# A change to a kernel

A Trainium2 kernel in raw Bass for eight cores. Each change is traced through the code before it is run; then its result is given, and at the end why.

## The inputs

From the reference program:

~~~python
D_MODEL = 1024
BATCH = 4
SEQ = 4096
DEPTH = 1
N_Q_HEADS = 16
N_KV_HEADS = 4
HEAD_DIM = 64
Q_WIDTH = N_Q_HEADS * HEAD_DIM
KV_WIDTH = N_KV_HEADS * HEAD_DIM
WINDOW = 128
BLOCK = 128
GMLP_WIDTH = 1024
GMLP_GROUPS = 8
GMLP_GROUP_DIM = GMLP_WIDTH // GMLP_GROUPS
CHUNK = 128
D_FF = 4 * D_MODEL
LN_EPS = 1e-5
DEEPNORM_ALPHA = (2 * DEPTH) ** 0.25
DEEPNORM_BETA = (8 * DEPTH) ** -0.25
IN_SPLITS = (Q_WIDTH, KV_WIDTH, KV_WIDTH, 2 * GMLP_WIDTH, D_MODEL, D_MODEL)
IN_WIDTH = sum(IN_SPLITS)
kernel_name = "hybrid_swa_gmlp_gated_deepnorm"
def setup_inputs(seed: int = 0) -> dict:
    key = jax.random.key(seed)
    ks = jax.random.split(key, 18)
    f32 = jnp.float32
    L = DEPTH
    def nrm(k, shape, s):
        return jax.random.normal(k, shape, f32) * s
    return {
        "x": jax.random.normal(ks[0], (BATCH, SEQ, D_MODEL), f32),
        "w_in": nrm(ks[1], (L, D_MODEL, IN_WIDTH), D_MODEL ** -0.5),
        "b_in": nrm(ks[2], (L, IN_WIDTH), 0.02),
        "attn_sinks": nrm(ks[3], (L, N_Q_HEADS), 0.5),
        "gmlp_ln_g": 1.0 + nrm(ks[4], (L, GMLP_WIDTH), 0.05),
        "gmlp_ln_b": nrm(ks[5], (L, GMLP_WIDTH), 0.02),
        "gmlp_w_s": nrm(ks[6], (L, GMLP_GROUPS, CHUNK, CHUNK), CHUNK ** -0.5),
        "gmlp_b_s": 1.0 + nrm(ks[7], (L, GMLP_GROUPS, CHUNK), 0.1),
        "w_branch_attn": nrm(ks[8], (L, Q_WIDTH, D_MODEL), Q_WIDTH ** -0.5),
        "w_branch_gmlp": nrm(ks[9], (L, GMLP_WIDTH, D_MODEL), GMLP_WIDTH ** -0.5),
        "w_out": nrm(ks[10], (L, D_MODEL, D_MODEL), DEEPNORM_BETA * D_MODEL ** -0.5),
        "ln1_g": 1.0 + nrm(ks[11], (L, D_MODEL), 0.05),
        "ln1_b": nrm(ks[12], (L, D_MODEL), 0.02),
        "w_up": nrm(ks[13], (L, D_MODEL, D_FF), D_MODEL ** -0.5),
        "w_down": nrm(ks[14], (L, D_FF, D_MODEL), DEEPNORM_BETA * D_FF ** -0.5),
        "ln2_g": 1.0 + nrm(ks[15], (L, D_MODEL), 0.05),
        "ln2_b": nrm(ks[16], (L, D_MODEL), 0.02),
    }
~~~

## The kernel

This version passes the check below. Parts that the changes do not touch are left out, as marked.

~~~python
import contextlib
import numpy as np
import concourse.bass as bass
import concourse.mybir as mybir
from concourse.bass_utils import run_bass_kernel_spmd
F32 = mybir.dt.float32
BF16 = mybir.dt.bfloat16
AF = mybir.ActivationFunctionType
ALU = mybir.AluOpType
AX = mybir.AxisListType
D = 1024
SEQ = 4096
BATCH = 4
NCORES = 8
TOK = 2048
NB = 8
G = NB * 128
NG = TOK // G
NSLOT = 6
ALPHA = 2.0 ** 0.25
EPS = 1e-5
IN_W = 5632
DFF = 4096
NEG = -1.0e30
class Buf:
    __slots__ = ("name", "last_w", "readers")
    def __init__(self, name):
        self.name = name
        self.last_w = None
        self.readers = []
class Op:
    __slots__ = ("eng", "fn", "deps", "dma", "chan", "ndma", "signal", "ev_sem", "ev_val")
    def __init__(self, eng, fn, dma, chan, ndma):
        self.eng = eng
        self.fn = fn
        self.deps = set()
        self.dma = dma
        self.chan = chan
        self.ndma = ndma
        self.signal = False
        self.ev_sem = None
        self.ev_val = None
ENGS = ("pe", "act", "dve", "pool", "sp")
class Prog:
    def __init__(self, nc, same_engine_sync=True):
        self.nc = nc
        self.ops = {e: [] for e in ENGS}
        self.same_engine_sync = same_engine_sync
    def op(self, eng, fn, reads=(), writes=(), dma=False, chan=None, ndma=1):
        o = Op(eng, fn, dma, chan, ndma)
        for b in reads:
            if b.last_w is not None:
                o.deps.add(b.last_w)
        for b in writes:
            if b.last_w is not None:
                o.deps.add(b.last_w)
            for r in b.readers:
                o.deps.add(r)
        for b in reads:
            b.readers.append(o)
        for b in writes:
            b.last_w = o
            b.readers = []
        o.deps.discard(o)
        if dma:
            if chan is None:
                chan = (list(writes) + list(reads))[0]
            o.chan = chan
        self.ops[eng].append(o)
        return o
    @staticmethod
    def alias_after(new_bufs, old_bufs):
        acc = []
        for b in old_bufs:
            if b.last_w is not None:
                acc.append(b.last_w)
            acc += b.readers
        for nb in new_bufs:
            nb.readers = nb.readers + acc
    def build(self, final_waits=()):
# ... lines 81 to 106 left out
        with contextlib.ExitStack() as st:
            esem = {e: st.enter_context(nc.semaphore("s_" + e)) for e in ENGS if e != "sp"}
            csem = {id(c): st.enter_context(nc.semaphore("c_%d" % i)) for i, c in enumerate(chans)}
# ... lines 110 to 147 left out
            def _(eng):
                run("pe", eng)
            @block.scalar
            def _(eng):
                run("act", eng)
            @block.vector
            def _(eng):
                run("dve", eng)
            @block.gpsimd
            def _(eng):
                run("pool", eng)
            @block.sync
            def _(eng):
                run("sp", eng, tail=final_waits)
def build_program():
    nc = bass.Bass("TRN2", target_bir_lowering=False)
    def din(name, shape):
        return nc.dram_tensor(name, list(shape), F32, kind="ExternalInput").ap()
# ... lines 166 to 173 left out
    bcol_d = din("bcol", [128, 52])
    brow_d = din("brow", [128, 256])
    bzv_d = din("bzv", [128, 1024])
# ... lines 177 to 184 left out
    y_d = nc.dram_tensor("y", [TOK, D], F32, kind="ExternalOutput").ap()
    w_in_v = w_in_d.rearrange("(k p) n -> p k n", p=128)
# ... lines 187 to 191 left out
    xT_v = xT_d.rearrange("(k p) t -> p k t", p=128)
    with contextlib.ExitStack() as st:
        def sb(name, shape, dt=F32):
            return st.enter_context(nc.sbuf_tensor(name, list(shape), dt))
        P = Prog(nc)
        xT = sb("xT_s", [128, 8, G + 128], BF16)
        reg1 = sb("reg1", [128, 8192], F32)
# ... lines 199 to 201 left out
        VW = 66
        KD = 4 * (G + 128)
        regK = sb("regK", [128, KD + (NB + 1) * 4 * VW], BF16)
        ring = [sb("ring%d" % i, [128, 4096], BF16) for i in range(NSLOT)]
# ... lines 206 to 211 left out
        bcol = sb("bcol_s", [128, 52])
        hgate = sb("hgate", [128, 16])
        brow = sb("brow_s", [128, 256])
# ... lines 215 to 219 left out
        NST = 4
# ... lines 221 to 224 left out
        ps = st.enter_context(nc.psum_tensor("ps", [128, 8, 512], F32))
# ... lines 226 to 236 left out
        kdT = regK[:, 0:KD].rearrange("p (h t) -> p h t", h=4)
        Vaug = regK[:, KD:].rearrange("p (b h w) -> p b h w", b=NB + 1, h=4)
        rK32 = regK[:, 0:6144].bitcast(F32)
        xres = [rK32[:, i * 1024:(i + 1) * 1024] for i in range(3)]
        bzv = rK32[:, 0:1024]
        B_ps = [Buf("ps%d" % i) for i in range(8)]
        B_h = [Buf("h%d" % i) for i in range(12)]
        B_ring = [[Buf("ring%d" % i)] for i in range(NSLOT)]
# ... lines 245 to 250 left out
        C = {n: Buf(n) for n in ("bcol", "hgate", "brow", "ident", "sinks", "wsT", "tril", "Cg", "wsTb", "masks", "mhalf", "ones")}
        def h2(i):
            return scr[:, i:i + 2, :].rearrange("p a n -> p (a n)"), [B_h[i], B_h[i + 1]]
        def h1(i):
            return scr[:, i, :], [B_h[i]]
        cyc = {}
        def rot(name, n):
            v = cyc.get(name, 0)
            cyc[name] = (v + 1) % n
            return v
        pool = {"banks": list(range(8)), "i": 0}
        def set_banks(banks):
            pool["banks"] = banks
            pool["i"] = 0
        def bank():
            b = pool["banks"][pool["i"] % len(pool["banks"])]
            pool["i"] += 1
            return b
        def bank2():
            while pool["banks"][pool["i"] % len(pool["banks"])] % 2:
                pool["i"] += 1
            b = bank()
            bank()
            return b
        def flat2(b):
            return ps[:, b:b + 2, :].rearrange("p b n -> p (b n)")
        def tt(out, in0, in1, op, R, W, eng="dve"):
            return P.op(eng, lambda e: e.tensor_tensor(out=out, in0=in0, in1=in1, op=op), reads=R, writes=W)
        def stt(out, in0, scalar, in1, op0, op1, R, W):
            return P.op("dve", lambda e: e.scalar_tensor_tensor(out=out, in0=in0, scalar=scalar, in1=in1, op0=op0, op1=op1),
                        reads=R, writes=W)
        def ts(out, in0, s1, op0, R, W, s2=None, op1=None):
            if op1 is None:
                return P.op("dve", lambda e: e.tensor_scalar(out=out, in0=in0, scalar1=s1, scalar2=None, op0=op0), reads=R, writes=W)
            return P.op("dve", lambda e: e.tensor_scalar(out=out, in0=in0, scalar1=s1, scalar2=s2, op0=op0, op1=op1), reads=R, writes=W)
        def act(out, in_, func, R, W, bias=0.0, scale=1.0):
            return P.op("act", lambda e: e.activation(out=out, in_=in_, func=func, bias=bias, scale=scale), reads=R, writes=W)
        def cp(out, in_, R, W):
            return P.op("dve", lambda e: e.tensor_copy(out=out, in_=in_), reads=R, writes=W)
        def ld(dst, src, W, after=()):
            o = P.op("sp", lambda e: e.dma_start(out=dst, in_=src), writes=W, dma=True)
            o.deps.update(after)
            return o
        def mm8(out, lhs, rhs, R, W):
            pairs = [(lhs(k), rhs(k)) for k in range(8)]
            def f(e):
                r = None
                for k, (a, b) in enumerate(pairs):
                    r = e.matmul(out, lhsT=a, rhs=b, start=(k == 0), stop=(k == 7))
                return r
            return P.op("pe", f, reads=R, writes=W)
        def cols(view, c0):
            return lambda e, s: [e.dma_start(out=s[:, :].rearrange("p (k n) -> p k n", k=8), in_=view[:, :, c0:c0 + 512])], 1
        def pair(vA, cA, vB, cB):
            def f(e, s):
                dA = s[:, 0:2048].rearrange("p (k n) -> p k n", k=8)
                dB = s[:, 2048:4096].rearrange("p (k n) -> p k n", k=8)
                return [e.dma_start(out=dA, in_=vA[:, :, cA:cA + 256]), e.dma_start(out=dB, in_=vB[:, :, cB:cB + 256])]
            return f, 2
        def down(f0):
            return lambda e, s: [e.dma_start(out=s[:, :].rearrange("p (f n) -> p f n", f=4), in_=w_down_v[:, f0:f0 + 4, :])], 1
# ... lines 312 to 324 left out
        def ring_pump():
            while rs["free"] and rs["next"] < len(stream):
                cid, (loader, ndma) = stream[rs["next"]]
                rs["next"] += 1
                s = rs["free"].pop(0)
                rs["where"][cid] = s
                new = Buf("ringn")
                Prog.alias_after([new], B_ring[s])
                B_ring[s] = [new]
                P.op("pool", (lambda loader, s: lambda e: loader(e, ring[s]))(loader, s), writes=[new], dma=True, ndma=ndma,
                     chan=ring_chan[s])
        ring_chan = [Buf("ringc%d" % i) for i in range(NSLOT)]
        def acquire(cid):
            ring_pump()
            s = rs["where"][cid]
            return ring[s], B_ring[s]
        def w8(cid):
            s, b = acquire(cid)
            return s[:, :].rearrange("p (k n) -> p k n", k=8), b
        def w8p(cid, hf):
            s, b = acquire(cid)
            return s[:, hf * 2048:(hf + 1) * 2048].rearrange("p (k n) -> p k n", k=8), b
        def release(cid):
            s = rs["where"].pop(cid)
            rs["free"].append(s)
            ring_pump()
        B_x = {"h": [Buf("xh")], 0: [Buf("x0_%d" % i) for i in range(4)], 1: [Buf("x1")]}
        def load_x(g, part):
            lo, hi = {"h": (0, 128), 0: (128, 640), 1: (640, 1152)}[part]
            P.op("pool", lambda e: [e.dma_start(out=xT[:, :, lo:hi], in_=xT_v[:, :, g * G + lo:g * G + hi])],
                 writes=B_x[part], dma=True, ndma=1, chan=B_x[part][0])
        ld(bcol[:], bcol_d[:, :], [C["bcol"]])
        B_bzv = Buf("bzv")
        B_cst = Buf("cst")
        r3f = reg3[:].rearrange("p h e t -> p (h e t)").bitcast(F32)
        rs["where"][(0, "zv", 0)] = 0
        rs["where"][(0, "zv", 1)] = 1
        rs["free"] = rs["free"][2:]
        rs["next"] = 2
        B_ring[0] = [Buf("r0_%d" % i) for i in range(4)]
        B_ring[1] = [Buf("r1_%d" % i) for i in range(4)]
        B_x[1] = [Buf("x1_%d" % i) for i in range(4)]
        def first_x(th, kp):
            lo, k0, k1 = 128 + th * 512, 2 * kp, 2 * kp + 2
            P.op("pool", lambda e: e.dma_start(out=xT[:, k0:k1, lo:lo + 512], in_=xT_v[:, k0:k1, lo:lo + 512]),
                 writes=[B_x[th][kp]], dma=True)
        def first_w(s, kp):
            k0, k1 = 2 * kp, 2 * kp + 2
            P.op("pool", lambda e: e.dma_start(out=ring[s][:, k0 * 512:k1 * 512].rearrange("p (k n) -> p k n", k=2),
                                               in_=w_in_v[:, k0:k1, 2560 + s * 512:3072 + s * 512]),
                 writes=[B_ring[s][kp]], dma=True)
        for kp in range(4):
            first_x(0, kp)
            first_w(0, kp)
        for kp in range(4):
            first_w(1, kp)
        for kp in range(4):
            first_x(1, kp)
        ring_pump()
        load_x(0, "h")
        P.op("dve", lambda e: e.memset(mhalf[:], -0.5), writes=[C["mhalf"]])
        ts(hgate[:], bcol[:, 16:32], 0.5, ALU.mult, [C["bcol"]], [C["hgate"]])
        t01, t2, idf = r3f[:, 0:1024], r3f[:, 1024:1152], r3f[:, 1152:1280]
        ones = r3f[:, 1280:1344].bitcast(BF16)
        def load_consts(after):
            ld(t01, wsT_d.rearrange("p g t -> p (g t)"), [B_cst], after)
            ld(t2, trilT_d[:, :], [B_cst])
            ld(idf, ident_d[:, :], [B_cst])
            ld(Cg[:].rearrange("p g t -> p (g t)"), bs_d[:, :], [C["Cg"]])
            ld(brow[:], brow_d[:, :], [C["brow"]])
            ld(masks[:, 0, :], amask_d[:, :], [C["masks"]])
            ld(masks[:, 1, :], amask0_d[:, :], [C["masks"]])
            ld(sinks[:], sinks_d[:, :], [C["sinks"]])
        def prepare_consts():
            tt(wsTb[:], t01.rearrange("p (g t) -> p g t", g=8), t2.unsqueeze(1).broadcast_to([128, 8, 128]), ALU.mult,
               [B_cst], [C["wsTb"]])
            cp(identb[:], idf, [B_cst], [C["ident"]])
            P.op("dve", lambda e: e.memset(ones, 1.0), writes=[C["ones"]])
        def spatial_bias():
            b = bank2()
            def fC(e):
                e.matmul(ps[:, b, :], lhsT=ones, rhs=wsTb[:, 0:4, :].rearrange("p g t -> p (g t)"), start=True, stop=True)
                return e.matmul(ps[:, b + 1, :], lhsT=ones, rhs=wsTb[:, 4:8, :].rearrange("p g t -> p (g t)"), start=True, stop=True)
            P.op("pe", fC, reads=[C["ones"], C["wsTb"]], writes=[B_ps[b], B_ps[b + 1]])
            for gi in range(8):
                stt(Cg[:, gi, :], ps[:, b + gi // 4, (gi % 4) * 128:(gi % 4 + 1) * 128], bcol[:, 40 + gi:41 + gi], Cg[:, gi, :],
                    ALU.mult, ALU.add, [B_ps[b + gi // 4], C["bcol"], C["Cg"]], [C["Cg"]])
            ts(negsink[:], sinks[:], -1.0, ALU.mult, [C["sinks"]], [C["sinks"]])
            P.op("dve", lambda e: e.tensor_reduce(out=negsk4[:], in_=negsink[:].rearrange("p (h j) -> p h j", h=4), axis=AX.X, op=ALU.min),
                 reads=[C["sinks"]], writes=[C["sinks"]])
        def load_ln(idx):
            ld(lnbuf[:], lnrep_d[:, 2 * idx:2 * idx + 2, :], [B_ln])
        def ln_stats(src, R, eps, halves=(0, 1), s=None):
            if s is None:
                s = rot("st", NST)
            t, b = lst[:, s, :], B_st[s]
            for h in halves:
                P.op("dve", (lambda h: lambda e: e.bn_stats(out=t[:, h * 6:h * 6 + 6], in_=src[:, h * 512:(h + 1) * 512]))(h), reads=R, writes=[b])
            if 1 in halves:
                P.op("dve", lambda e: e.bn_aggr(out=t[:, 12:14], in_=t[:, 0:12]), reads=[b], writes=[b])
                ts(t[:, 14:15], t[:, 13:14], eps, ALU.add, [b], [b])
                P.op("pool", lambda e: e.tensor_tensor(out=t[:, 15:16], in0=t[:, 14:15], in1=mhalf[:, 0:1], op=ALU.pow),
                     reads=[b, C["mhalf"]], writes=[b])
            return s
        def pipeline(n, stages, skew, hook=None):
            for t in range(n + max(skew)):
                for fn, sk in zip(stages, skew):
                    if 0 <= t - sk < n:
                        fn(t - sk)
                if hook is not None:
                    hook(t)
        out_ops = []
        def group(g, prev, bzv_buf):
            B_bzv = bzv_buf
            B_vln = [Buf("vln%d" % b) for b in range(NB)]
            B_uT = [[Buf("uT") for _ in range(2)] for _ in range(8)]
            B_sg = [Buf("sg0"), Buf("sg1")]
            if prev is not None:
                for b in range(NB):
                    Prog.alias_after([B_vln[b]], [prev["x1"][b // 2]])
                for e_ in range(8):
                    Prog.alias_after(B_uT[e_], [prev["x1"][4 + e_ // 2]])
                Prog.alias_after(B_sg, prev["x1T"])
                B_bzv = prev["bzv"]
            set_banks(list(range(8)))
            wz0, bz0 = w8((g, "zv", 0))
            wz1, bz1 = w8((g, "zv", 1))
            wz = [wz0, wz1]
            zc = [dict() for _ in range(NB)]
            def zv_evac(blk, b2):
                zt, bzt = h2(6 + 2 * rot("zt", 3))
                tt(zt, flat2(b2), bzv, ALU.add, [B_ps[b2], B_ps[b2 + 1], B_bzv], bzt)
                act(zt, zt, AF.Gelu_apprx_tanh, bzt, bzt)
                zc[blk] = (zt, bzt)
            def zv_A(blk):
                b2 = bank2()
                xs = slice(128 + blk * 128, 256 + blk * 128)
                mm8(ps[:, b2, :], lambda k: xT[:, k, xs], lambda k: wz[0][:, k, :], bz0 + B_x[blk // 4], [B_ps[b2]])
                mm8(ps[:, b2 + 1, :], lambda k: xT[:, k, xs], lambda k: wz[1][:, k, :], bz1 + B_x[blk // 4], [B_ps[b2 + 1]])
                zv_evac(blk, b2)
            def zv_B(blk):
                zt, bzt = zc[blk]
                zc[blk] = (zt, bzt, ln_stats(zt, bzt, EPS))
            def zv_C(blk):
                zt, bzt, s = zc[blk]
                t = lst[:, s, :]
                ts(vln[:, blk, :], zt, t[:, 12:13], ALU.subtract, bzt + [B_st[s]], [B_vln[blk]], t[:, 15:16], ALU.mult)
            def zv_half(th, half, kps, evac):
                for kp in kps:
                    def fz(e, kp=kp):
                        r = None
                        for k in (2 * kp, 2 * kp + 1):
                            for b4 in range(4):
                                c0 = 128 + th * 512 + b4 * 128
                                r = e.matmul(ps[:, 4 * half + b4, :], lhsT=xT[:, k, c0:c0 + 128], rhs=wz[half][:, k, :],
                                             start=(k == 0), stop=(k == 7))
                        return r
                    o = P.op("pe", fz, reads=[B_x[th][kp], B_ring[half][kp]], writes=B_ps[4 * half:4 * half + 4])
                if evac:
                    for b4 in range(4):
                        if half == 0:
                            zc[th * 4 + b4] = h2(4 + 2 * b4)
                        zt, bzt = zc[th * 4 + b4]
                        hs = slice(half * 512, half * 512 + 512)
                        tt(zt[:, hs], ps[:, 4 * half + b4, :], bzv[:, hs], ALU.add, [B_ps[4 * half + b4], B_bzv], [bzt[half]])
                        if half == 1:
                            act(zt, zt, AF.Gelu_apprx_tanh, bzt, bzt)
                return o
            if g == 0:
                zv_half(0, 0, range(2), False)
                o = zv_half(0, 0, range(2, 3), False)
                ld(bzv, bzv_d[:, :], [B_bzv], [o])
                zv_half(0, 0, range(3, 4), True)
                zv_half(0, 1, range(4), True)
                rest = []
                for b4 in range(4):
                    zv_B(b4)
                    if b4 >= 1:
                        zv_C(b4 - 1)
                zv_C(3)
                o = zv_half(1, 0, range(1), False)
                load_consts([o])
                zv_half(1, 1, range(1), False)
                zv_half(1, 0, range(1, 3), False)
                zv_half(1, 1, range(1, 3), False)
                zv_half(1, 0, range(3, 4), True)
                zv_half(1, 1, range(3, 4), True)
                rest = [lambda: zv_B(4), lambda: [zv_B(5), zv_C(4)], lambda: [zv_B(6), zv_C(5)], lambda: [zv_B(7), zv_C(6)],
                        lambda: [zv_C(7), prepare_consts()], spatial_bias]
            else:
                pipeline(NB, [zv_A, zv_B, zv_C], [0, 1, 2])
                rest = []
            release((g, "zv", 0))
            release((g, "zv", 1))
            def zu(e_, th):
                w, bw = w8((g, "zu", e_ // 4))
                b = bank()
                mm8(ps[:, b, :], lambda k: w[:, k, (e_ % 4) * 128:(e_ % 4 + 1) * 128], lambda k: xT[:, k, 128 + th * 512:640 + th * 512],
                    bw + B_x[th], [B_ps[b]])
                act(uT[:, e_, th * 512:(th + 1) * 512], ps[:, b, :], AF.Gelu_apprx_tanh, [B_ps[b], C["bcol"]], [B_uT[e_][th]],
                    bias=bcol[:, 8 + e_:9 + e_])
            def spatial(gi, th):
                b = bank()
                def f(e):
                    r = None
                    for b4 in range(4):
                        r = e.matmul(ps[:, b, b4 * 128:(b4 + 1) * 128], lhsT=vln[:, th * 4 + b4, gi * 128:(gi + 1) * 128], rhs=wsTb[:, gi, :],
                                     start=True, stop=True)
                    return r
                P.op("pe", f, reads=B_vln[th * 4:th * 4 + 4] + [C["wsTb"]], writes=[B_ps[b]])
                tq, btq = h1(rot("tq", 3))
                stt(tq.rearrange("p (a t) -> p a t", a=4), ps[:, b, :].rearrange("p (a t) -> p a t", a=4), bcol[:, 32 + gi:33 + gi],
                    Cg[:, gi, :].unsqueeze(1).broadcast_to([128, 4, 128]), ALU.mult, ALU.add, [B_ps[b], C["bcol"], C["Cg"]], btq)
                tt(sgT[:, th, gi, :], tq, uT[:, gi, th * 512:(th + 1) * 512], ALU.mult, btq + [B_uT[gi][th]], [B_sg[th]])
            for e_ in range(8):
                for th in range(2):
                    zu(e_, th)
                    if rest and e_ * 2 + th >= 2:
                        rest.pop(0)()
                if e_ % 4 == 3:
                    release((g, "zu", e_ // 4))
                if e_ >= 4:
                    for th in range(2):
                        spatial(e_ - 4, th)
            B_kd = Buf("kd")
            B_V = Buf("V")
            Prog.alias_after([B_kd, B_V], [B_bzv])
            wkv, bkv = w8((g, "kv", 0))
            for c_ in range(2):
                for part, t0, n in (("h", 0, 128), (0, 128, 512), (1, 640, 512)):
                    b = bank()
                    mm8(ps[:, b, 0:n], lambda k: wkv[:, k, c_ * 128:(c_ + 1) * 128], lambda k: xT[:, k, t0:t0 + n], bkv + B_x[part], [B_ps[b]])
                    for half in range(2):
                        hk = 2 * c_ + half
                        pr = slice(half * 64, half * 64 + 64)
                        po = slice(64 - half * 64, 128 - half * 64)
                        act(kdT[pr, hk, t0:t0 + n], ps[pr, b, 0:n], AF.Identity, [B_ps[b], C["bcol"]], [B_kd], bias=bcol[pr, 48 + hk:49 + hk])
                        ts(kdT[po, hk, t0:t0 + n], ps[pr, b, 0:n], bcol[pr, 48 + hk:49 + hk], ALU.add, [B_ps[b], C["bcol"]], [B_kd])
                if c_ == 0:
                    for e_ in (4, 5):
                        for th in range(2):
                            spatial(e_, th)
            P.op("pool", lambda e: e.memset(Vaug[:, :, :, 64:65], 1.0), writes=[B_V])
            for b0 in (0, 1, 3, 5, 7):
                if b0 in (1, 5):
                    for th in range(2):
                        spatial(6 + b0 // 5, th)
                nb_ = 1 if b0 == 0 else 2
                b = bank()
                def fv(e, b0=b0, nb_=nb_, b=b):
                    r = None
                    for i in range(nb_):
                        for k in range(8):
                            r = e.matmul(ps[:, b, i * 256:(i + 1) * 256], lhsT=xT[:, k, (b0 + i) * 128:(b0 + i + 1) * 128], rhs=wkv[:, k, 256:512],
                                         start=(k == 0), stop=(k == 7))
                    return r
                P.op("pe", fv, reads=bkv + (B_x["h"] if b0 == 0 else B_x[0] if b0 < 5 else B_x[1]), writes=[B_ps[b]])
                tt(Vaug[:, b0:b0 + nb_, :, 0:64], ps[:, b, 0:nb_ * 256].rearrange("p (b h d) -> p b h d", b=nb_, h=4),
                   brow[:].rearrange("p (h d) -> p h d", h=4).unsqueeze(1).broadcast_to([128, nb_, 4, 64]), ALU.add,
                   [B_ps[b], C["brow"]], [B_V])
            release((g, "kv", 0))
            B_q = [[Buf("q") for _ in range(2)] for _ in range(8)]
            B_at = [Buf("at0"), Buf("at1")]
            if prev is None:
                Prog.alias_after(B_at, [B_cst, C["ones"]])
            else:
                for th in range(2):
                    Prog.alias_after([B_at[th]], prev["h"][0][th])
                    Prog.alias_after([b_[th] for b_ in B_q], prev["h"][1][th])
            B_mb = [[Buf("mb") for _ in range(2)] for _ in range(8)]
            for th in range(2):
                Prog.alias_after([m[th] for m in B_mb], B_vln if th == 0 else [b for u in B_uT for b in u])
            B_mT = [Buf("mT0"), Buf("mT1")]
            gate = {}
            def q_unit(e_, th):
                w, bw = w8((g, "q", e_ // 4))
                b = bank()
                mm8(ps[:, b, :], lambda k: w[:, k, (e_ % 4) * 128:(e_ % 4 + 1) * 128], lambda k: xT[:, k, 128 + th * 512:640 + th * 512],
                    bw + B_x[th], [B_ps[b]])
                act(qT[:, th, e_, :], ps[:, b, :], AF.Identity, [B_ps[b], C["bcol"]], [B_q[e_][th]], bias=bcol[:, e_:e_ + 1])
            def gate_unit(kind, e_, th):
                w, bw = w8p((g, kind, e_ // 2), 0)
                b = bank()
                mm8(ps[:, b, :], lambda k: w[:, k, (e_ % 2) * 128:(e_ % 2 + 1) * 128], lambda k: xT[:, k, 128 + th * 512:640 + th * 512],
                    bw + B_x[th], [B_ps[b]])
                tg, btg = h1(9 + rot("tg", 3))
                c0 = (0 if kind == "ga" else 8) + e_
                act(tg, ps[:, b, :], AF.Tanh, [B_ps[b], C["hgate"]], btg, bias=hgate[:, c0:c0 + 1], scale=0.5)
                gate[kind, e_, th] = (tg, btg)
            def branch_unit(kind, e_, th):
                w, bw = w8p((g, kind, e_ // 2), 1)
                b = bank()
                src, bs_ = (sgT, B_sg[th]) if kind == "gb" else (attnT, B_at[th])
                mm8(ps[:, b, :], lambda k: w[:, k, (e_ % 2) * 128:(e_ % 2 + 1) * 128], lambda k: src[:, th, k, :], bw + [bs_], [B_ps[b]])
                tg, btg = gate.pop((kind, e_, th))
                if kind == "gb":
                    stt(mixb[:, th, e_, :], tg, 1.0, ps[:, b, :], ALU.add, ALU.mult, btg + [B_ps[b]], [B_mb[e_][th]])
                else:
                    stt(tg, tg, 1.0, ps[:, b, :], ALU.add, ALU.mult, btg + [B_ps[b]], btg)
                    tt(mixT[:, th, e_, :], tg, mixb[:, th, e_, :], ALU.add, btg + [B_mb[e_][th]], [B_mT[th]])
# ... lines 625 to 628 left out
            def rel(cid):
                return lambda: release(cid)
            gbs = []
            for e_ in range(8):
                for th in range(2):
                    gbs.append([lambda e_=e_, th=th: gate_unit("gb", e_, th)])
                    gbs.append([lambda e_=e_, th=th: branch_unit("gb", e_, th)])
                if e_ % 2 == 1:
                    gbs[-1].append(rel((g, "gb", e_ // 2)))
            gas = []
            for e_ in range(8):
                gas.append([lambda e_=e_: gate_unit("ga", e_, 0)])
                gas.append([lambda e_=e_: branch_unit("ga", e_, 0)])
            for i, q_ in enumerate(qs):
                dense.append([q_] if i < 7 else [q_, rel((g, "q", 0)), rel((g, "q", 1))])
                dense.append(gbs.pop(0))
            dense += gbs
            set_banks([5, 6, 7])
            units = [(th, hk, b) for th in range(2) for hk in range(4) for b in range(4)]
            NU = len(units)
            cx = [dict() for _ in units]
            def att_S(t):
                th, hk, bb = units[t]
                blk = th * 4 + bb
                def f(e):
                    r = None
                    for cb in range(2):
                        for b_ in range(2):
                            hq = hk * 4 + cb * 2 + b_
                            base = (hq % 2) * 64
                            r = e.matmul(ps[:, b_, cb * 256:(cb + 1) * 256], lhsT=qT[base:base + 64, th, hq // 2, bb * 128:(bb + 1) * 128],
                                         rhs=kdT[base:base + 64, hk, blk * 128:blk * 128 + 256], start=True, stop=True)
                    return r
                P.op("pe", f, reads=[B_q[2 * hk][th], B_q[2 * hk + 1][th], B_kd], writes=[B_ps[0], B_ps[1]])
                ms, bms = h2(2 * rot("ms", 2))
                mi = 1 if (g == 0 and blk == 0) else 0
                ai = (t // 4) % 3
                mx = amx[:, ai, :]
                P.op("dve", lambda e: e.tensor_tensor_reduce(
                    out=ms.rearrange("p (j s) -> p j s", j=4), in0=flat2(0).rearrange("p (j s) -> p j s", j=4),
                    in1=masks[:, mi, :].unsqueeze(1).broadcast_to([128, 4, 256]), scale=1.0, scalar=-3.0e38, op0=ALU.add, op1=ALU.max,
                    accum_out=mx[:, bb:bb + 1]), reads=[B_ps[0], B_ps[1], C["masks"]], writes=bms + [B_amx[ai]])
                stt(mx[:, 4 + bb:5 + bb], mx[:, bb:bb + 1], -0.125, negsk4[:, hk:hk + 1], ALU.mult, ALU.min, [B_amx[ai], C["sinks"]], [B_amx[ai]])
                pt, bpt = h1(4 + rot("P", 3))
                p16 = pt.bitcast(BF16)
                act(p16, ms, AF.Exp, bms + [B_amx[ai]], bpt, bias=mx[:, 4 + bb:5 + bb], scale=0.125)
                cx[t].update(p16=p16, bpt=bpt)
                if bb == 3:
                    bt = bes[:, ai, :]
                    P.op("pool", lambda e: e.tensor_tensor(
                        out=bt[:, 0:16].rearrange("p (b j) -> p b j", b=4), in0=negsink[:, hk * 4:hk * 4 + 4].unsqueeze(1).broadcast_to([128, 4, 4]),
                        in1=mx[:, 4:8].unsqueeze(2).broadcast_to([128, 4, 4]), op=ALU.subtract), reads=[B_amx[ai], C["sinks"]], writes=[B_bes[ai]])
                    act(bt[:, 16:32], bt[:, 0:16], AF.Exp, [B_bes[ai]], [B_bes[ai]], scale=-1.0)
            def att_T(t):
                c = cx[t]
                b = 2 + rot("ptb", 2)
                PTp = ps[:, b, :].bitcast(BF16).rearrange("p (j c q) -> p j c q", j=4, c=2)
                def f(e):
                    r = None
                    for j in range(4):
                        pj = (j % 2) * 2 + j // 2
                        for cc in range(2):
                            r = e.transpose(out=PTp[:, j, cc, :], in_=c["p16"][:, pj * 256 + cc * 128:pj * 256 + (cc + 1) * 128], identity=identb[:])
                    return r
                P.op("pe", f, reads=c["bpt"] + [C["ident"]], writes=[B_ps[b]])
                pts, bpts = h1(7 + rot("PT", 2))
                c["pts"] = pts.bitcast(BF16).rearrange("p (j c q) -> p j c q", j=4, c=2)
                c["bpts"] = bpts
                act(pts.bitcast(BF16), ps[:, b, :].bitcast(BF16), AF.Copy, [B_ps[b]], bpts)
            def att_V(t):
                th, hk, bb = units[t]
                blk = th * 4 + bb
                c = cx[t]
                Ov = ps[:, 4, 0:512].rearrange("p (j w) -> p j w", w=128)
                def f(e):
                    r = None
                    for j in range(4):
                        for cc in range(2):
                            r = e.matmul(Ov[:, j, 0:65], lhsT=c["pts"][:, j, cc, :], rhs=Vaug[:, blk + cc, hk, 0:65], start=(cc == 0), stop=(cc == 1))
                    return r
                P.op("pe", f, reads=c["bpts"] + [B_V], writes=[B_ps[4]])
                c["Ov"] = Ov
            def att_C(t):
                th, hk, bb = units[t]
                c = cx[t]
                ai = (t // 4) % 3
                di = t % 2
                d = den[:, di, :]
                Ov = c["Ov"]
                tt(d[:, 0:4], Ov[:, :, 64:65].rearrange("p j o -> p (j o)"), bes[:, ai, 16 + bb * 4:20 + bb * 4], ALU.add, [B_ps[4], B_bes[ai]], [B_den[di]])
                P.op("dve", lambda e: e.reciprocal(out=d[:, 4:8], in_=d[:, 0:4]), reads=[B_den[di]], writes=[B_den[di]])
                bi = (t // 4) % 2
                tt(ablk[:, bi, bb, :].rearrange("p (j d) -> p j d", j=4), Ov[:, :, 0:64], d[:, 4:8].unsqueeze(2).broadcast_to([128, 4, 64]), ALU.mult,
                   [B_ps[4], B_den[di]], [B_ablk[bi]])
            def att_A(t):
                th, hk, bb = units[t]
                if bb != 3:
                    return
                bi = (t // 4) % 2
                b = 2 + rot("ptb", 2)
                AT = ps[:, b, :].bitcast(BF16).rearrange("p (e q) -> p e q", e=2)
                def f(e):
                    r = None
                    for e2 in range(2):
                        for b4 in range(4):
                            r = e.transpose(out=AT[:, e2, b4 * 128:(b4 + 1) * 128], in_=ablk[:, bi, b4, e2 * 128:(e2 + 1) * 128], identity=identb[:])
                    return r
                P.op("pe", f, reads=[B_ablk[bi], C["ident"]], writes=[B_ps[b]])
                cp(attnT[:, th, 2 * hk:2 * hk + 2, :], AT, [B_ps[b]], [B_at[th]])
            SK = 5
            NT = NU + SK
# ... lines 740 to 742 left out
            for t in range(NT):
# ... lines 744 to 747 left out
                nxt = min(int(round((t + 1) * per)), len(todo))
                part = todo[done:nxt]
                done = nxt
                cut = (len(part) + 1) // 2
                for it in part[:cut]:
                    for f_ in it:
                        f_()
                if 0 <= t - 2 < NU:
                    att_T(t - 2)
                if 0 <= t - 5 < NU:
                    att_A(t - 5)
                for it in part[cut:]:
                    for f_ in it:
                        f_()
                if 0 <= t - 3 < NU:
                    att_V(t - 3)
                if t == NU:
                    for th in range(2):
                        Prog.alias_after([B_mT[th]], [b_[th] for b_ in B_q])
            todo = todo[done:]
            B_xr = [Buf("xr%d" % i) for i in range(3)]
            Prog.alias_after(B_xr, [B_kd, B_V])
            B_x1 = [Buf("x1_%d" % b) for b in range(NB)]
            B_x1T = [Buf("x1T%d" % b) for b in range(NB)]
            Prog.alias_after(B_x1T, B_sg)
            load_ln(0)
            def load_xres(blk):
                row0 = g * G + blk * 128
                ld(xres[blk % 3], x_d[row0:row0 + 128, :], [B_xr[blk % 3]])
            for blk in range(3):
                load_xres(blk)
            set_banks(list(range(8)))
            for it in todo:
                for f_ in it:
                    f_()
            Prog.alias_after(B_x1[0:4], [m[0] for m in B_mb])
            oc = [dict() for _ in range(NB)]
            def o_A(blk):
                th, bb = blk // 4, blk % 4
                b2 = bank2()
                for half in range(2):
                    w, bw = w8((g, "o", half))
                    mm8(ps[:, b2 + half, :], lambda k: mixT[:, th, k, bb * 128:(bb + 1) * 128], lambda k: w[:, k, :], bw + [B_mT[th]], [B_ps[b2 + half]])
                r1, br1 = h2(2 * rot("r1", 3))
                stt(r1, xres[blk % 3], 2.0 * ALPHA, flat2(b2), ALU.mult, ALU.add, [B_xr[blk % 3], B_ps[b2], B_ps[b2 + 1]], br1)
                if blk + 3 < NB:
                    load_xres(blk + 3)
                oc[blk] = (r1, br1, ln_stats(r1, br1, 4.0 * EPS))
            def ln_affine(r, br, s, out, bout):
                t = lst[:, s, :]
                stt(r, r, t[:, 12:13], lnbuf[:, 0, :], ALU.subtract, ALU.mult, br + [B_st[s], B_ln], br)
                stt(out, r, t[:, 15:16], lnbuf[:, 1, :], ALU.mult, ALU.add, br + [B_st[s], B_ln], bout)
            def o_B(blk):
                r1, br1, s = oc[blk]
                ln_affine(r1, br1, s, x1[:, blk, :], [B_x1[blk]])
                xb, bxb = h1(6 + rot("xb", 3))
                act(xb.bitcast(BF16), x1[:, blk, :], AF.Copy, [B_x1[blk]], bxb)
                oc[blk] = (xb.bitcast(BF16), bxb)
            def o_C(blk):
                th, bb = blk // 4, blk % 4
                xb, bxb = oc[blk]
                b = bank()
                XT = ps[:, b, :].bitcast(BF16).rearrange("p (e t) -> p e t", e=8)
                def f(e):
                    r = None
                    for e_ in range(8):
                        r = e.transpose(out=XT[:, e_, :], in_=xb[:, e_ * 128:(e_ + 1) * 128], identity=identb[:])
                    return r
                P.op("pe", f, reads=bxb + [C["ident"]], writes=[B_ps[b]])
                act(x1T[:, th, :, bb * 128:(bb + 1) * 128], XT, AF.Copy, [B_ps[b]], [B_x1T[blk]])
            B_hT = [[[Buf("hT") for _ in range(2)] for _ in range(16)] for _ in range(2)]
            def up_unit(fh, fi, th):
                fidx = fh * 16 + fi
                w, bw = w8((g, "up", fidx // 4))
                b = bank()
                mm8(ps[:, b, :], lambda k: w[:, k, (fidx % 4) * 128:(fidx % 4 + 1) * 128], lambda k: x1T[:, th, k, :], bw + B_x1T[th * 4:th * 4 + 4], [B_ps[b]])
                sq, bsq = h1(9 + rot("sq", 3))
                act(sq, ps[:, b, :], AF.Square, [B_ps[b]], bsq)
                stt(hreg[fi // 8][:, th, fi % 8, :], ps[:, b, :], 0.0, sq, ALU.is_gt, ALU.mult, [B_ps[b]] + bsq, [B_hT[fh][fi][th]])
            for e_ in range(8):
                gate_unit("ga", e_, 1)
                branch_unit("ga", e_, 1)
                if e_ % 2 == 1:
                    release((g, "ga", e_ // 2))
                if 0 <= e_ < 4:
                    o_A(e_)
                if 1 <= e_ < 5:
                    o_B(e_ - 1)
                if 3 <= e_ < 7:
                    o_C(e_ - 3)
            Prog.alias_after(B_x1[4:8], [m[1] for m in B_mb])
            if g + 1 < NG:
                load_x(g + 1, 0)
                load_x(g + 1, 1)
                load_x(g + 1, "h")
            ups = [(fi, th) for th in range(2) for fi in range(16)]
            for th in range(2):
                Prog.alias_after([B_hT[0][fi][th] for fi in range(8)], [B_at[th]])
            Prog.alias_after([B_hT[0][fi][0] for fi in range(8, 16)], [B_mT[0]])
            for t in range(4, 12):
                if t < 10:
                    for _ in range(2):
                        up_unit(0, *ups.pop(0))
                if t < NB:
                    o_A(t)
                    if t == 7:
                        release((g, "o", 0))
                        release((g, "o", 1))
                        Prog.alias_after([B_hT[0][fi][1] for fi in range(8, 16)], [B_mT[1]])
                if 0 <= t - 5 < 4 and t >= 5:
                    o_B(t - 1)
                if t >= 10:
                    for _ in range(2):
                        up_unit(0, *ups.pop(0))
                if 4 <= t - 3 < NB:
                    o_C(t - 3)
            B_bzn = None
            if g + 1 < NG:
                B_bzn = Buf("bzv")
                Prog.alias_after([B_bzn], B_xr)
                ld(bzv, bzv_d[:, :], [B_bzn])
            def mlp(fh, ups):
                if fh == 1:
                    ups = [(fi, th) for fi in range(16) for th in range(2)]
                    for fi in range(16):
                        for th in range(2):
                            Prog.alias_after([B_hT[1][fi][th]], [B_hT[0][fi][th]])
                    load_ln(1)
                for fi, th in ups:
# ... lines 877 to 880 left out
                wd = [s[:, :].rearrange("p (f n) -> p f n", f=4) for s, _ in dsl]
                dc = [dict() for _ in range(NB)]
                def dmm(blk, b2, quarter, halves):
                    th, bb = blk // 4, blk % 4
                    def f(e):
                        r = None
                        for fi in range(quarter * 4, quarter * 4 + 4):
                            for half in halves:
                                r = e.matmul(ps[:, b2 + half, :], lhsT=hreg[fi // 8][:, th, fi % 8, bb * 128:(bb + 1) * 128],
                                             rhs=wd[quarter][:, fi % 4, half * 512:(half + 1) * 512], start=(fi == 0), stop=(fi == 15))
                        return r
                    P.op("pe", f, reads=dsl[quarter][1] + [B_hT[fh][fi][th] for fi in range(quarter * 4, quarter * 4 + 4)],
                         writes=[B_ps[b2 + h] for h in halves])
# ... lines 894 to 946 left out
        P.build(final_waits=out_ops)
    mybir.codegen_inst_isa_subclasses(nc)
    return nc
def _rep(v, n=128):
    return np.ascontiguousarray(np.broadcast_to(np.asarray(v, np.float32)[None], (n,) + tuple(np.shape(v))))
# ... lines 952 to 965 left out
    bcol = f(np.concatenate([bq, bzu, bga, bgg, gcol, gbcol, bkd], axis=1))
    brow = f(_rep(b[1280:1536]))
    bzv = f(_rep(b[2560:3584]))
# ... lines 969 to 986 left out
        bi, half = c // 2, c % 2
        t0 = half * TOK
# ... lines 989 to 995 left out
        xT = f(np.concatenate([halo, xs], axis=0).T)
# ... lines 997 to 1005 left out
        bi, half = c // 2, c % 2
# ... lines 1007 to 1009 left out
~~~

## The check

Each version is built for the chip and then run in the instruction-level simulator with its race detector on. The run must end, and the outputs must be finite and agree with the reference within bounds. A version can fail by a data race, a semaphore race, a deadlock, NaN or inf, wrong values, a read of memory that it has not written, or a refusal by the build. The simulator fills memory that was never written with NaN and refuses most reads of bytes that still belong to an earlier tile.

## Change 1, to the kernel above

~~~diff
--- before.py
+++ after.py
@@ -353,7 +353,6 @@
             lo, hi = {"h": (0, 128), 0: (128, 640), 1: (640, 1152)}[part]
             P.op("pool", lambda e: [e.dma_start(out=xT[:, :, lo:hi], in_=xT_v[:, :, g * G + lo:g * G + hi])],
                  writes=B_x[part], dma=True, ndma=1, chan=B_x[part][0])
-        ld(bcol[:], bcol_d[:, :], [C["bcol"]])
         B_bzv = Buf("bzv")
         B_cst = Buf("cst")
         r3f = reg3[:].rearrange("p h e t -> p (h e t)").bitcast(F32)
@@ -364,6 +363,19 @@
         B_ring[0] = [Buf("r0_%d" % i) for i in range(4)]
         B_ring[1] = [Buf("r1_%d" % i) for i in range(4)]
         B_x[1] = [Buf("x1_%d" % i) for i in range(4)]
+        stage = [(reg1[:, i * 1024:(i + 1) * 1024], Buf("stage%d" % i)) for i in range(8)]
+        for kp in range(4):
+            k0, k1 = 2 * kp, 2 * kp + 2
+            for i, src in ((0, xT_v[:, k0:k1, 128:640]), (1, w_in_v[:, k0:k1, 2560:3072])):
+                sg_, bsg = stage[2 * kp + i]
+                ld(sg_.rearrange("p (k n) -> p k n", k=2), src, [bsg])
+        ld(bcol[:], bcol_d[:, :], [C["bcol"]])
+        ld(bzv, bzv_d[:, :], [B_bzv])
+        casts = []
+        for kp in range(4):
+            k0, k1 = 2 * kp, 2 * kp + 2
+            casts.append(cp(xT[:, k0:k1, 128:640], stage[2 * kp][0].rearrange("p (k n) -> p k n", k=2), [stage[2 * kp][1]], [B_x[0][kp]]))
+            act(ring[0][:, k0 * 512:k1 * 512], stage[2 * kp + 1][0], AF.Copy, [stage[2 * kp + 1][1]], [B_ring[0][kp]])
         def first_x(th, kp):
             lo, k0, k1 = 128 + th * 512, 2 * kp, 2 * kp + 2
             P.op("pool", lambda e: e.dma_start(out=xT[:, k0:k1, lo:lo + 512], in_=xT_v[:, k0:k1, lo:lo + 512]),
@@ -372,10 +384,7 @@
             k0, k1 = 2 * kp, 2 * kp + 2
             P.op("pool", lambda e: e.dma_start(out=ring[s][:, k0 * 512:k1 * 512].rearrange("p (k n) -> p k n", k=2),
                                                in_=w_in_v[:, k0:k1, 2560 + s * 512:3072 + s * 512]),
-                 writes=[B_ring[s][kp]], dma=True)
-        for kp in range(4):
-            first_x(0, kp)
-            first_w(0, kp)
+                 writes=[B_ring[s][kp]], dma=True).deps.add(casts[1])
         for kp in range(4):
             first_w(1, kp)
         for kp in range(4):
@@ -439,7 +448,10 @@
             B_vln = [Buf("vln%d" % b) for b in range(NB)]
             B_uT = [[Buf("uT") for _ in range(2)] for _ in range(8)]
             B_sg = [Buf("sg0"), Buf("sg1")]
-            if prev is not None:
+            if prev is None:
+                for b in range(NB):
+                    Prog.alias_after([B_vln[b]] + B_uT[b], [b_ for _, b_ in stage])
+            else:
                 for b in range(NB):
                     Prog.alias_after([B_vln[b]], [prev["x1"][b // 2]])
                 for e_ in range(8):
@@ -492,8 +504,7 @@
                 return o
             if g == 0:
                 zv_half(0, 0, range(2), False)
-                o = zv_half(0, 0, range(2, 3), False)
-                ld(bzv, bzv_d[:, :], [B_bzv], [o])
+                zv_half(0, 0, range(2, 3), False)
                 zv_half(0, 0, range(3, 4), True)
                 zv_half(0, 1, range(4), True)
                 rest = []
@@ -546,25 +557,26 @@
                 if e_ >= 4:
                     for th in range(2):
                         spatial(e_ - 4, th)
-            B_kd = Buf("kd")
-            B_V = Buf("V")
-            Prog.alias_after([B_kd, B_V], [B_bzv])
+            B_kd = [[Buf("kd") for _ in range(6)] for _ in range(4)]
+            B_V = [Buf("V") for _ in range(NB + 2)]
+            B_kv = [b_ for row in B_kd for b_ in row] + B_V
+            Prog.alias_after(B_kv, [B_bzv])
             wkv, bkv = w8((g, "kv", 0))
             for c_ in range(2):
-                for part, t0, n in (("h", 0, 128), (0, 128, 512), (1, 640, 512)):
+                for ip, (part, t0, n) in enumerate((("h", 0, 128), (0, 128, 512), (1, 640, 512))):
                     b = bank()
                     mm8(ps[:, b, 0:n], lambda k: wkv[:, k, c_ * 128:(c_ + 1) * 128], lambda k: xT[:, k, t0:t0 + n], bkv + B_x[part], [B_ps[b]])
                     for half in range(2):
                         hk = 2 * c_ + half
                         pr = slice(half * 64, half * 64 + 64)
                         po = slice(64 - half * 64, 128 - half * 64)
-                        act(kdT[pr, hk, t0:t0 + n], ps[pr, b, 0:n], AF.Identity, [B_ps[b], C["bcol"]], [B_kd], bias=bcol[pr, 48 + hk:49 + hk])
-                        ts(kdT[po, hk, t0:t0 + n], ps[pr, b, 0:n], bcol[pr, 48 + hk:49 + hk], ALU.add, [B_ps[b], C["bcol"]], [B_kd])
+                        act(kdT[pr, hk, t0:t0 + n], ps[pr, b, 0:n], AF.Identity, [B_ps[b], C["bcol"]], [B_kd[hk][ip]], bias=bcol[pr, 48 + hk:49 + hk])
+                        ts(kdT[po, hk, t0:t0 + n], ps[pr, b, 0:n], bcol[pr, 48 + hk:49 + hk], ALU.add, [B_ps[b], C["bcol"]], [B_kd[hk][3 + ip]])
                 if c_ == 0:
                     for e_ in (4, 5):
                         for th in range(2):
                             spatial(e_, th)
-            P.op("pool", lambda e: e.memset(Vaug[:, :, :, 64:65], 1.0), writes=[B_V])
+            P.op("pool", lambda e: e.memset(Vaug[:, :, :, 64:65], 1.0), writes=[B_V[NB + 1]])
             for b0 in (0, 1, 3, 5, 7):
                 if b0 in (1, 5):
                     for th in range(2):
@@ -581,7 +593,7 @@
                 P.op("pe", fv, reads=bkv + (B_x["h"] if b0 == 0 else B_x[0] if b0 < 5 else B_x[1]), writes=[B_ps[b]])
                 tt(Vaug[:, b0:b0 + nb_, :, 0:64], ps[:, b, 0:nb_ * 256].rearrange("p (b h d) -> p b h d", b=nb_, h=4),
                    brow[:].rearrange("p (h d) -> p h d", h=4).unsqueeze(1).broadcast_to([128, nb_, 4, 64]), ALU.add,
-                   [B_ps[b], C["brow"]], [B_V])
+                   [B_ps[b], C["brow"]], B_V[b0:b0 + nb_])
             release((g, "kv", 0))
             B_q = [[Buf("q") for _ in range(2)] for _ in range(8)]
             B_at = [Buf("at0"), Buf("at1")]
@@ -659,7 +671,7 @@
                             r = e.matmul(ps[:, b_, cb * 256:(cb + 1) * 256], lhsT=qT[base:base + 64, th, hq // 2, bb * 128:(bb + 1) * 128],
                                          rhs=kdT[base:base + 64, hk, blk * 128:blk * 128 + 256], start=True, stop=True)
                     return r
-                P.op("pe", f, reads=[B_q[2 * hk][th], B_q[2 * hk + 1][th], B_kd], writes=[B_ps[0], B_ps[1]])
+                P.op("pe", f, reads=[B_q[2 * hk][th], B_q[2 * hk + 1][th]] + B_kd[hk], writes=[B_ps[0], B_ps[1]])
                 ms, bms = h2(2 * rot("ms", 2))
                 mi = 1 if (g == 0 and blk == 0) else 0
                 ai = (t // 4) % 3
@@ -706,7 +718,7 @@
                         for cc in range(2):
                             r = e.matmul(Ov[:, j, 0:65], lhsT=c["pts"][:, j, cc, :], rhs=Vaug[:, blk + cc, hk, 0:65], start=(cc == 0), stop=(cc == 1))
                     return r
-                P.op("pe", f, reads=c["bpts"] + [B_V], writes=[B_ps[4]])
+                P.op("pe", f, reads=c["bpts"] + [B_V[blk], B_V[blk + 1], B_V[NB + 1]], writes=[B_ps[4]])
                 c["Ov"] = Ov
             def att_C(t):
                 th, hk, bb = units[t]
@@ -766,7 +778,7 @@
                         Prog.alias_after([B_mT[th]], [b_[th] for b_ in B_q])
             todo = todo[done:]
             B_xr = [Buf("xr%d" % i) for i in range(3)]
-            Prog.alias_after(B_xr, [B_kd, B_V])
+            Prog.alias_after(B_xr, B_kv)
             B_x1 = [Buf("x1_%d" % b) for b in range(NB)]
             B_x1T = [Buf("x1T%d" % b) for b in range(NB)]
             Prog.alias_after(B_x1T, B_sg)
@@ -800,6 +812,7 @@
             def o_B(blk):
                 r1, br1, s = oc[blk]
                 ln_affine(r1, br1, s, x1[:, blk, :], [B_x1[blk]])
+            def o_K(blk):
                 xb, bxb = h1(6 + rot("xb", 3))
                 act(xb.bitcast(BF16), x1[:, blk, :], AF.Copy, [B_x1[blk]], bxb)
                 oc[blk] = (xb.bitcast(BF16), bxb)
@@ -826,6 +839,8 @@
                 stt(hreg[fi // 8][:, th, fi % 8, :], ps[:, b, :], 0.0, sq, ALU.is_gt, ALU.mult, [B_ps[b]] + bsq, [B_hT[fh][fi][th]])
             for e_ in range(8):
                 gate_unit("ga", e_, 1)
+                if 2 <= e_ < 6:
+                    o_K(e_ - 2)
                 branch_unit("ga", e_, 1)
                 if e_ % 2 == 1:
                     release((g, "ga", e_ // 2))
@@ -856,6 +871,7 @@
                         Prog.alias_after([B_hT[0][fi][1] for fi in range(8, 16)], [B_mT[1]])
                 if 0 <= t - 5 < 4 and t >= 5:
                     o_B(t - 1)
+                    o_K(t - 1)
                 if t >= 10:
                     for _ in range(2):
                         up_unit(0, *ups.pop(0))
~~~

### Trace

1. Hunks in order.
- `ld(bcol...)` moves later on the sp queue.
- Eight fp32 `stage` slices of `reg1` are loaded on sp. DVE casts them into `xT[:, k0:k1, 128:640]` and ACT into `ring[0]`. The `bzv` load moves up.
- `first_w` gains a dep on `casts[1]`; the loop `first_x(0, kp)`/`first_w(0, kp)` goes.
- Group 0 aliases `B_vln` and `B_uT` after the stage bufs.
- The late `bzv` load goes.
- `B_kd` becomes 4×6 bufs and `B_V` 10 bufs. The ACT and DVE evacuations of `ps[pr, b, 0:n]` now write different bufs.
- The V add, `att_S`, `att_V` and the `B_xr` alias use the new bufs.
- `o_K` is split off `o_B` and called in two loops.

2. Stage shapes. `reg1` is [128, 8192] fp32; slot i covers columns i·1024 to (i+1)·1024, and slot 7 ends at 8192. For kp=0, slot 0 takes `xT_v[:, 0:2, 128:640]`, shape [128,2,512], and slot 1 takes `w_in_v[:, 0:2, 2560:3072]`, also [128,2,512]. kp=2 uses slots 4 and 5, kp=3 uses slots 6 and 7. Both sides are fp32, so the sp DMA does not cast; the Trainium skill, "DMA: Bandwidth & Descriptors", ties casting DMAs to GpSimd only. The DVE copy and the ACT `AF.Copy` go SBUF to SBUF, fp32 to bf16. `ring[0][:, k0*512:k1*512]` is 1024 wide, matching a slot. No new tensor is allocated.

3. Are the casts and their readers ordered? Each cast reads `[stage[..][1]]`, whose `last_w` is its own load, with `chan` defaulting to that buf, so each load has its own semaphore. The casts write `B_x[0][kp]` and `B_ring[0][kp]`, and `zv_half` reads `[B_x[th][kp], B_ring[half][kp]]`. Columns 2560:3072 equal the removed `first_w(0, kp)` range at s=0. The removed pool DMAs carried no waits that others used beyond those same bufs. `casts[1]` has no deps on pool, so the new dep forms no cycle.

4. Stage reuse. The definitions of `vln` and `uT` are left out. `alias_after([B_vln[b]] + B_uT[b], all stage bufs)` adds every stage load and cast to the readers, so the first writes in `zv_C` and `zu` wait for them. `B_x1` is aliased after `B_mb`, and `B_mb` after `B_vln`/`B_uT`, which carries the order further. For those names the reuse is closed.

5. `bcol` and `bzv`. The new `ld(bcol...)` is still traced before `ts(hgate[:], bcol[:, 16:32], ...)`, so the read depends on it. `ld(bzv, ...)` writes the outer `B_bzv`; `group` reads `bzv_buf`, and the call that passes it is left out. `regK` has no earlier writer in the printed lines.

6. Writes to `kdT`. For c_=0, ip=0, half=0: ACT writes `kdT[0:64, 0, 0:128]` under `B_kd[0][0]`, and DVE writes `kdT[64:128, 0, 0:128]` under `B_kd[0][3]`. For c_=1, ip=2, half=1: ACT writes `kdT[64:128, 3, 640:1152]` under `B_kd[3][2]`, and DVE writes `kdT[0:64, 3, 640:1152]` under `B_kd[3][5]`. The SBUF targets are disjoint. `att_S` reads all six bufs `B_kd[hk]`, so its reads are covered.

7. What else did the single `B_kd` order? Both evacuations read `ps[pr, b, 0:n]`: same bank, same partitions, same columns. In `Prog.op`, a read adds only `b.last_w` as a dep, so two reads of `B_ps[b]` are never ordered with each other. Before the change, `ts(...)` wrote `[B_kd]` whose `last_w` was the `act(...)`, so DVE waited for ACT, and the next ACT waited for DVE. After the change, for c_=0, ip=0, half=0:
- ACT deps: the `mm8` into bank b, the `bcol` load, and the `bzv` load and its readers through `alias_after(B_kv, [B_bzv])`.
- DVE deps: the same set. `B_kd[0][3]` has no `last_w`.
Neither depends on the other. Both are released by completion of the same matmul group and read quadrants 0 and 1 of bank b.

8. Does a neighbour order them by accident? Ahead of the `ts` on DVE stand the `stt` and `tt` of `spatial(3, 1)`; the `tt` waits on `B_uT[3][1]`, an ACT op from `zu(3, 1)`, long before the K evacuation. Ahead of the `act` on ACT stands the `zu(7, 1)` Gelu, whose aliases reach only the stage loads and casts. The aliased `bzv` readers are early DVE adds, which put ACT after old DVE work, not after this `ts`. Nothing printed links the pair. The same holds for half=1 (quadrants 2 and 3) and for the 512-column trips ip=1 and ip=2: twelve pairs per group. The Trainium skill, "PSUM — Partial Sum Buffer", states that two engines on one bank × quadrant collide, ScalarE read against VectorE read included, with wrong data for the readers. `build` is partly left out; the deps it receives contain no edge for this pair. This is an unordered PSUM bank conflict.

9. V bufs. b0 = 0, 1, 3, 5, 7 write `B_V[0:1]`, `[1:3]`, `[3:5]`, `[5:7]`, `[7:9]`, which cover blocks 0 to 8. The memset of column 64 uses `B_V[9]`; the adds write columns 0:64. With VW=66, a row is 132 bytes, the add covers bytes 0 to 127 and the memset bytes 128 and 129: disjoint. `att_V` at blk=0 reads `B_V[0]`, `B_V[1]`, `B_V[9]`; at blk=7 it reads `B_V[7]`, `B_V[8]`, `B_V[9]`. `alias_after(B_xr, B_kv)` collects all 34 bufs before `xres` is loaded.

10. `o_K` order. Block 0: `o_A` at e_=0, `o_B` at e_=1, `o_K` at e_=2, `o_C` at e_=3. Block 3: `o_A` at 3, `o_B` at 4, `o_K` at 5, `o_C` at 6. So `oc[blk]` holds the pair when `o_C` unpacks it. The `xb` rotation gives `h1(6)`, `h1(7)`, `h1(8)`, `h1(6)`; `o_K(3)` at e_=5 reuses `B_h[6]` after `o_C(0)` was traced at e_=3, and it waits for that reader. In the second loop, t=5..8 runs `o_B(4..7)` then `o_K(4..7)` on slots 7, 8, 6, 7; `o_C(4)` is traced at t=7, before `o_K(7)` reuses slot 7 at t=8. `o_K` reads `[B_x1[blk]]`, written by `ln_affine`. These steps close.

11. Weighing. Staging, casts, V bufs and `o_K` close on printed lines. The one fault is steps 7 and 8: the missing edge between the ACT and DVE reads of `ps[pr, b, 0:n]` is absent on every schedule, first in group 0 at c_=0, part "h". The residual doubt is whether the check reports a read against a read in one bank. The forecast is a data race in the form of a PSUM bank conflict.

Verdict before the run: it fails with a data race (chance of passing: 30 in 100).

### Result

The version failed with a data race.

~~~text
PsumBankConflict: PSUM bank conflict (core 0): DVE READ(ps) and the earlier Activation READ(ps) both use PSUM bank 2, partitions 0-31, and nothing orders them: the earlier instruction is Activation instruction #29 and engine DVE is only synchronized with Activation instructions through #25.
Prior Instruction I-6832 : ACT Activation out=[dt.bfloat16@regK_set:[[6984, 64], [1, 128]]] in=[dt.float32@ps_set+1024:[[4096, 64], [1, 128]], dt.float32@bcol_s_set+48:[[52, 64], [1, 1]], 1, 0] func=ActivationFunctionType.Identity  update:S[s_act]++1
Current Instruction I-8224 : DVE TensorScalarPtr out=[dt.bfloat16@regK_set+446976:[[6984, 64], [1, 128]]] in=[dt.float32@ps_set+1024:[[4096, 64], [1, 128]], dt.float32@bcol_s_set+48:[[52, 64], [1, 1]]] op0=AluOpType.add reverse0=False op1=AluOpType.bypass reverse1=False apply_transpose=False is_tensor_scalar_addr=False is_scalar_tensor_tensor=False is_tensor_tensor_scan=False negate_second_output=False  update:S[s_dve]++1
~~~

## Trying a fix

Steps 7 and 8 found it. Offset 1024 is bank 2; both outputs fit c_=0, part "h", half=0, DVE's starting at partition 64 (446976 = 64 × 6984). Splitting `B_kd` removed the edge. Each of the twelve `ts` calls needs a dependency on its own `act`.

~~~diff
--- before.py
+++ after.py
@@ -571,6 +571,6 @@
                         pr = slice(half * 64, half * 64 + 64)
                         po = slice(64 - half * 64, 128 - half * 64)
-                        act(kdT[pr, hk, t0:t0 + n], ps[pr, b, 0:n], AF.Identity, [B_ps[b], C["bcol"]], [B_kd[hk][ip]], bias=bcol[pr, 48 + hk:49 + hk])
-                        ts(kdT[po, hk, t0:t0 + n], ps[pr, b, 0:n], bcol[pr, 48 + hk:49 + hk], ALU.add, [B_ps[b], C["bcol"]], [B_kd[hk][3 + ip]])
+                        ka = act(kdT[pr, hk, t0:t0 + n], ps[pr, b, 0:n], AF.Identity, [B_ps[b], C["bcol"]], [B_kd[hk][ip]], bias=bcol[pr, 48 + hk:49 + hk])
+                        ts(kdT[po, hk, t0:t0 + n], ps[pr, b, 0:n], bcol[pr, 48 + hk:49 + hk], ALU.add, [B_ps[b], C["bcol"]], [B_kd[hk][3 + ip]]).deps.add(ka)
                 if c_ == 0:
                     for e_ in (4, 5):
~~~

Each DVE read now waits for the ACT read of the same quadrants. The ACT read of half=1 may overlap the DVE read of half=0, but they use partitions 64-127 and 0-63, and the message counts by quadrant. The next matmul into the bank waits for both readers. The edge points to an op traced earlier, so no cycle arises. A second fault in left-out uses of `reg1` or `regK` remains the main risk. Chance of passing: 88 in 100.

The patched version passed the check.

The pass confirms that one edge from `act` to `ts` in each of the twelve pairs per group closes the reported conflict, and that the check accepts the ACT read of half=1 beside the DVE read of half=0. The patched version was not run on a chip. The patch cures the fault. It gives up the overlap within each pair and keeps the finer `B_kd` and `B_V`, the staging and `o_K`. The risk that the forecast placed in left-out lines did not show.

## Why change 1 failed

The deciding rule is from the Trainium skill, "PSUM — Partial Sum Buffer": two engines on one bank × quadrant collide, reads against reads included, while different quadrants of one bank run clean. `Prog.op` orders a read only after `b.last_w`. Before the change, the shared write to `[B_kd]` kept the two reads apart.

A run of the failing version on a chip would be harmed whenever the two reads overlap, with a collision error and, by that page, mostly wrong data for the readers.

The trace in hindsight. The forecast was right. Steps 7 and 8 decided it and hold: one found the missing edge, the other excluded an accidental order and supplied the rule. Step 11 named the first pair, which the message confirms. The result settles step 11's doubt: the check reports a read against a read in one bank. It also shows that the left-out `build` adds no such edge. Steps 4, 5 and 8 rested partly on left-out lines (`vln` and `uT` definitions, the `group` call, `build`). The patched version leaves the staging code unchanged and passes. The trace named no second fault, and the run showed none.

To carry over. When a change splits one dependency buffer into finer ones, list the pairs that the shared write used to order, and check whether two engines now access the same PSUM bank × quadrant, reads included, with no edge between them. Disjoint SBUF outputs do not make those PSUM reads safe.
